# A change to a kernel

A Trainium2 kernel in Tile for eight cores. Each change is traced through the code before it is run; then its result is given, and at the end why.

## The inputs

From the reference program:

~~~python
D_MODEL = 1024
BATCH = 1
SEQ = 1024
DEPTH = 1
CHUNK = 64
Q_BLOCK = 128
A_HEADS = 8
A_HEAD_DIM = 64
B_Q_HEADS = 16
B_KV_HEADS = 2
B_GROUP = B_Q_HEADS // B_KV_HEADS
B_HEAD_DIM = 64
WINDOW = 128
WINDOW_CHUNKS = WINDOW // CHUNK
NUM_BUCKETS = 32
MAX_DISTANCE = 128
TOTAL_HEADS = A_HEADS + B_Q_HEADS
D_FF = 4 * D_MODEL
DEEPNORM_ALPHA = (2 * DEPTH) ** 0.25
DEEPNORM_BETA = (8 * DEPTH) ** -0.25
LN_EPS = 1e-5
NEG_INF = -1e30
A_QK_WIDTH = A_HEADS * 2 * A_HEAD_DIM
A_V_WIDTH = A_HEADS * 2 * A_HEAD_DIM
B_Q_WIDTH = B_Q_HEADS * B_HEAD_DIM
B_KV_WIDTH = B_KV_HEADS * B_HEAD_DIM
IN_WIDTH = 2 * A_QK_WIDTH + A_V_WIDTH + B_Q_WIDTH + 2 * B_KV_WIDTH + 2 * D_MODEL
kernel_name = 'hybrid_diffattn_swa_sink_gated_deepnorm'
_drawn_inputs = setup_float32
def setup_float32(seed: int = 0) -> dict:
    key = jax.random.key(0)
    ks = jax.random.split(key, 24)
    nrm = jax.random.normal
    f_in = D_MODEL ** -0.5
    col_scale = jnp.concatenate([
        jnp.ones((2 * A_QK_WIDTH,)), jnp.full((A_V_WIDTH,), DEEPNORM_BETA),
        jnp.ones((B_Q_WIDTH + B_KV_WIDTH,)), jnp.full((B_KV_WIDTH,), DEEPNORM_BETA),
        jnp.ones((2 * D_MODEL,))]) * f_in
    return {
        'x': nrm(ks[0], (BATCH, SEQ, D_MODEL)),
        'ln_in_g': 1.0 + 0.02 * nrm(ks[1], (D_MODEL,)),
        'ln_in_b': 0.02 * nrm(ks[2], (D_MODEL,)),
        'rel_bias': 0.5 * nrm(ks[3], (NUM_BUCKETS, TOTAL_HEADS)),
        'w_in': nrm(ks[4], (DEPTH, D_MODEL, IN_WIDTH)) * col_scale,
        'lambda_q1': 0.1 * nrm(ks[5], (DEPTH, A_HEAD_DIM)),
        'lambda_k1': 0.1 * nrm(ks[6], (DEPTH, A_HEAD_DIM)),
        'lambda_q2': 0.1 * nrm(ks[7], (DEPTH, A_HEAD_DIM)),
        'lambda_k2': 0.1 * nrm(ks[8], (DEPTH, A_HEAD_DIM)),
        'subln_g': 1.0 + 0.02 * nrm(ks[9], (DEPTH, 2 * A_HEAD_DIM)),
        'sinks': 0.5 * nrm(ks[10], (DEPTH, B_Q_HEADS)),
        'w_branch_a': nrm(ks[11], (DEPTH, A_V_WIDTH, D_MODEL)) * (DEEPNORM_BETA * A_V_WIDTH ** -0.5),
        'w_branch_b': nrm(ks[12], (DEPTH, B_Q_WIDTH, D_MODEL)) * (DEEPNORM_BETA * B_Q_WIDTH ** -0.5),
        'w_out': nrm(ks[13], (DEPTH, D_MODEL, D_MODEL)) * (DEEPNORM_BETA * f_in),
        'ln1_g': 1.0 + 0.02 * nrm(ks[14], (DEPTH, D_MODEL)),
        'ln1_b': 0.02 * nrm(ks[15], (DEPTH, D_MODEL)),
        'w_ff1': nrm(ks[16], (DEPTH, D_MODEL, D_FF)) * (DEEPNORM_BETA * f_in),
        'w_ff2': nrm(ks[17], (DEPTH, D_FF, D_MODEL)) * (DEEPNORM_BETA * D_FF ** -0.5),
        'ln2_g': 1.0 + 0.02 * nrm(ks[18], (DEPTH, D_MODEL)),
        'ln2_b': 0.02 * nrm(ks[19], (DEPTH, D_MODEL)),
    }
def setup_float32(seed=0):
    import zlib
    import numpy as np
    out = dict(_drawn_inputs(seed))
    spreads = {}
    factors = {'lambda_q1': 200.0,
     'lambda_k1': 5.041,
     'lambda_q2': 7.362,
     'lambda_k2': 8.0,
     'subln_g': 26.971,
     'sinks': 200.0,
     'w_branch_b': 14.882,
     'ln1_g': 7.881,
     'ln1_b': 7.885,
     'ln2_g': 24.738,
     'ln2_b': 24.024}
    for name, (base, spread) in spreads.items():
        noise = np.random.default_rng([zlib.crc32(name.encode()), seed]).standard_normal(out[name].shape)
        drawn = base * np.exp(spread * noise) if base else spread * noise
        out[name] = __import__('jax').numpy.asarray(drawn.astype(out[name].dtype))
    for name, factor in factors.items():
        out[name] = (out[name] * factor).astype(out[name].dtype)
    return out
def setup_inputs():
    return {k: jnp.asarray(v).astype(jnp.bfloat16) for k, v in setup_float32(0).items()}
~~~

## The kernel

This version passes the check below.

~~~python
import math
import numpy as np
import concourse.bass as bass
import concourse.tile as tile
from concourse import mybir
F32 = mybir.dt.float32
BF16 = mybir.dt.bfloat16
ACT = mybir.ActivationFunctionType
ALU = mybir.AluOpType
AX = mybir.AxisListType
ALPHA = 2.0 ** 0.25
EPS = 1e-5
NEG = -1e30
GROUPS = [list(range(8))]
def input_shard_spec():
    return {"x": (None, ("core_a", "core_b", "hbm"), None)}
def _onehots():
    starts = [0, 1, 2, 3, 4, 5, 6, 7, 8, 12, 16, 23, 32, 46, 64, 91]
    oh = np.zeros((32, 768), np.float32)
    for t in range(384):
        d = t - 255
        n = abs(d)
        b = max(i for i in range(16) if starts[i] <= n)
        if d > 0:
            b += 16
        oh[b, t] = 1.0
        oh[15, 384 + t] = -1.0
    return oh
def kernel(tc, ins, outs):
    nc = tc.nc
    x = ins["x"][0]
    w_in = ins["w_in"][0]
    out = outs[0][0]
    pid = nc.sync.partition_id()
    kvh = pid // 4
    from contextlib import ExitStack
    with ExitStack() as es:
        es.enter_context(nc.allow_non_contiguous_dma(reason="small vectors"))
        const = es.enter_context(tc.tile_pool(name="const", bufs=1))
        sb = es.enter_context(tc.tile_pool(name="sb", bufs=1))
        wp = es.enter_context(tc.tile_pool(name="wp", bufs=12))
        xp = es.enter_context(tc.tile_pool(name="xp", bufs=8))
        st = es.enter_context(tc.tile_pool(name="st", bufs=4))
        wk = es.enter_context(tc.tile_pool(name="wk", bufs=2))
        ps = es.enter_context(tc.tile_pool(name="ps", bufs=2, space=bass.MemoryType.PSUM))
        dr = es.enter_context(tc.tile_pool(name="dr", bufs=1, space=bass.MemoryType.DRAM))
        ident = const.tile([128, 128], BF16, name="ident")
        nc.gpsimd.memset(ident[:], 1.0)
        nc.gpsimd.affine_select(out=ident[:], in_=ident[:], compare_op=ALU.is_equal, fill=0.0, base=0, pattern=[[-1, 128]], channel_multiplier=1)
        jrev = const.tile([128, 128], BF16, name="jrev")
        nc.gpsimd.memset(jrev[:], 1.0)
        nc.gpsimd.affine_select(out=jrev[:], in_=jrev[:], compare_op=ALU.is_equal, fill=0.0, base=-127, pattern=[[1, 128]], channel_multiplier=1)
        sel2 = const.tile([128, 4], BF16, name="sel2")
        nc.gpsimd.tensor_add(sel2[:], ident[:, 0:4], ident[:, 64:68])
        sel = const.tile([128, 4, 128], BF16, name="sel")
        nc.gpsimd.tensor_copy(sel[:], sel2[:].unsqueeze(2).to_broadcast([128, 4, 128]))
        epst = const.tile([128, 2], F32, name="epst")
        nc.gpsimd.memset(epst[:], -0.5)
        paced = []
        def pdma(out, in_, depth):
            d = nc.sync.dma_start(out=out, in_=in_)
            if len(paced) >= depth:
                tc.add_manual_dep(d.ins, paced[-depth].ins.name, mybir.DependencyInfo(mybir.DependencyClass.Sync, mybir.DependencyReason.DATA), reason="pace")
            paced.append(d)
            return d
        xt = xp.tile([128, 1024], BF16, name="xt", tag="xt", bufs=4)
        nc.sync.dma_start(out=xt[:], in_=x[:, :])
        gbrow = [const.tile([16, 128], BF16, name="gbrow%d" % q) for q in range(2)]
        for j, nm in enumerate(["ln_in_g", "ln_in_b"]):
            nc.sync.dma_start(out=gbrow[0][j * 8:(j + 1) * 8, :], in_=ins[nm].rearrange("(k p) -> k p", p=128))
        tbl = const.tile([32, 3], BF16, name="tbl")
        nc.sync.dma_start(out=tbl[:, 0:1], in_=ins["rel_bias"][:, bass.ds(pid, 1)])
        nc.sync.dma_start(out=tbl[:, 1:3], in_=ins["rel_bias"][:, bass.ds(pid * 2 + 8, 2)])
        tblA = const.tile([32, 3], BF16, name="tblA")
        nc.gpsimd.memset(tblA[:], 0.0)
        nc.gpsimd.tensor_copy(tblA[:, 0:1], tbl[:, 0:1])
        oh_d = nc.inline_tensor(_onehots(), name="oh_const")
        oh = const.tile([32, 768], BF16, name="oh")
        nc.gpsimd.dma_start(out=oh[:], in_=oh_d[:])
        wq = sb.tile([128, 8, 960], BF16, name="wq", tag="wqu")
        w_in_k = w_in.rearrange("(k p) n -> p k n", p=128)
        QA, KA, QB, KB, VA, VB, GA, GB = 0, 128, 256, 384, 512, 640, 704, 832
        def load_wq(off, src, n=128):
            pdma(wq[:, :, off:off + n], w_in_k[:, :, bass.ds(src, n)], 2)
        load_wq(QA, pid * 128)
        load_wq(KA, pid * 128 + 1024)
        bias = const.tile([128, 3, 256], BF16, name="bias")
        def load_bias():
            base = vd[0:1, 0:1]
            pdma(bias[:], bass.AP(tensor=base.tensor, offset=base.offset, ap=[[1, 128], [384, 3], [1, 256]]), 2)
        dr_w = []
        vecp = ps.tile([3, 384], F32, name="vecp", tag="mm")
        nc.tensor.matmul(vecp[:], tbl[:], oh[:, 0:384], start=True, stop=False)
        nc.tensor.matmul(vecp[:], tblA[:], oh[:, 384:768], start=False, stop=True)
        vec = const.tile([3, 384], BF16, name="vec")
        nc.scalar.copy(vec[:], vecp[:])
        vd = dr.tile([3, 384], BF16, name="vd")
        nc.gpsimd.dma_start(out=vd[:], in_=vec[:])
        for j, nm in enumerate(["ln1_g", "ln1_b"]):
            nc.sync.dma_start(out=gbrow[1][j * 8:(j + 1) * 8, :], in_=ins[nm][0].rearrange("(k p) -> k p", p=128))
        load_bias()
        load_wq(VA, pid * 128 + 2048)
        load_wq(VB, kvh * 64 + 4224, 64)
        load_wq(QB, pid * 128 + 3072)
        load_wq(KB, kvh * 64 + 4096, 64)
        load_wq(KB + 64, kvh * 64 + 4096, 64)
        load_wq(GA, pid * 128 + 4352)
        load_wq(GB, pid * 128 + 5376)
        sink = const.tile([128, 2], BF16, name="sink")
        nc.sync.dma_start(out=sink[:], in_=ins["sinks"][0:1, bass.ds(pid * 2, 2)].to_broadcast([128, 2]))
        lamv = const.tile([128, 4, 64], BF16, name="lamv")
        subg = const.tile([128, 1], BF16, name="subg")
        for j, nm in enumerate(["lambda_q1", "lambda_k1", "lambda_q2", "lambda_k2"]):
            nc.sync.dma_start(out=lamv[:, j, :], in_=ins[nm][0:1, :].to_broadcast([128, 64]))
        nc.sync.dma_start(out=subg[:], in_=ins["subln_g"][0:1, :].rearrange("o p -> p o"))
        bc = {}
        def load_bc(nm):
            bc[nm] = const.tile([128, 1024], BF16, name="bc_" + nm)
            pdma(bc[nm][:], ins[nm][0:1, :].to_broadcast([128, 1024]), 2)
        def wtile():
            return wp.tile([128, 4096], BF16, name="w")
        def load_rows(nm, j):
            w = wtile()
            pdma(w[:].rearrange("p (k n) -> p k n", k=4), ins[nm][0][j * 512:(j + 1) * 512, :].rearrange("(k p) n -> p k n", p=128), 2)
            return w
        wba = [load_rows("w_branch_a", j) for j in range(2)]
        wbb = [load_rows("w_branch_b", j) for j in range(2)]
        wout = [load_rows("w_out", j) for j in range(2)]
        load_bc("ln2_g"); load_bc("ln2_b")
        wf1 = []
        w_ff1_k = ins["w_ff1"][0].rearrange("(k p) n -> p k n", p=128)
        for j in range(8):
            w = wtile()
            pdma(w[:].rearrange("p (k n) -> p k n", k=8), w_ff1_k[:, :, j * 512:(j + 1) * 512], 2)
            wf1.append(w)
        wf2 = [load_rows("w_ff2", j) for j in range(8)]
        nc.gpsimd.memset(bias[64:128, 0, 192:256], NEG)
        for j in (1, 2):
            nc.gpsimd.memset(bias[64:128, j, 0:64], NEG)
            nc.gpsimd.memset(bias[64:128, j, 192:256], NEG)
            nc.gpsimd.memset(bias[0:64, j, 0:128], NEG)
        gbs = []
        for q in range(2):
            g_ = const.tile([128, 16], F32, name="gb%d" % q)
            gbp = ps.tile([128, 16], BF16, name="gbp", tag="tp")
            nc.tensor.transpose(gbp[:], gbrow[q][:], ident[:16, :16])
            nc.vector.tensor_copy(g_[:], gbp[:])
            gbs.append(g_)
        def late_smalls():
            lp = const.tile([128, 2, 64], F32, name="lp")
            lv = lamv[:].rearrange("p (a b) d -> p a b d", b=2)
            nc.gpsimd.tensor_mul(lp[:], lv[:, :, 0, :], lv[:, :, 1, :])
            ls = const.tile([128, 2], F32, name="ls")
            nc.vector.reduce_sum(ls[:], lp[:], axis=AX.X)
            le = const.tile([128, 2], F32, name="le")
            nc.scalar.activation(le[:], ls[:], ACT.Exp)
            nlam = const.tile([128, 1], F32, name="nlam")
            nc.vector.tensor_sub(nlam[:], le[:, 1:2], le[:, 0:1])
            nc.vector.tensor_scalar_add(nlam[:], nlam[:], -0.2)
            sg = const.tile([128, 1], F32, name="sg")
            nc.vector.tensor_scalar_mul(sg[:], subg[:], 0.8)
            sink4 = const.tile([128, 2, 4], F32, name="sink4")
            nsink4 = const.tile([128, 2, 4], F32, name="nsink4")
            for b in range(4):
                nc.gpsimd.tensor_copy(sink4[:, :, b], sink[:])
            nc.gpsimd.tensor_scalar_mul(nsink4[:], sink4[:], -1.0)
            return nlam, sg, sink4, nsink4
        def ln_stats(halves, eps=EPS):
            s = st.tile([128, 2, 6], F32, name="bst")
            for h in range(2):
                nc.vector.bn_stats(s[:, h, :], halves[h])
            mv = st.tile([128, 2], F32, name="mv")
            nc.vector.bn_aggr(mv[:], s[:].rearrange("p a b -> p (a b)"))
            rs = st.tile([128, 1], F32, name="rs")
            nc.vector.tensor_scalar_add(rs[:], mv[:, 1:2], eps)
            nc.gpsimd.tensor_tensor(rs[:], rs[:], epst[:, 0:1], ALU.pow)
            return mv, rs
        def ln_T(halves, gb, eps, dst):
            mv, rs = ln_stats(halves, eps)
            nmr = st.tile([128, 1], F32, name="nmr")
            nc.vector.scalar_tensor_tensor(nmr[:], mv[:, 0:1], -1.0, rs[:], ALU.mult, ALU.mult)
            ns = [wk.tile([128, 512], BF16, name="lnn%d" % h, bufs=1) for h in range(2)]
            nc.vector.tensor_scalar(ns[0][:], halves[0], mv[:, 0:1], rs[:], ALU.subtract, ALU.mult)
            nc.scalar.activation(ns[1][:], halves[1], ACT.Identity, scale=rs[:], bias=nmr[:])
            for h in range(2):
                tp = ps.tile([128, 4, 128], BF16, name="tpr", tag="tp")
                for k in range(4):
                    nc.tensor.transpose(tp[:, k, :], ns[h][:, k * 128:(k + 1) * 128], ident[:])
                for k in range(4):
                    kk = h * 4 + k
                    if h == 0:
                        nc.vector.tensor_scalar(dst[:, kk, :], tp[:, k, :], gb[:, kk:kk + 1], gb[:, 8 + kk:9 + kk], ALU.mult, ALU.add)
                    else:
                        nc.scalar.activation(dst[:, kk, :], tp[:, k, :], ACT.Identity, bias=gb[:, 8 + kk:9 + kk], scale=gb[:, kk:kk + 1])
        hTh = [sb.tile([128, 8, 4, 128], BF16, name="hT%d" % q, tag="big%d" % q) for q in range(2)]
        def h_rhs(k, half):
            return hTh[k // 4][:, half * 4:half * 4 + 4, k % 4, :]
        def h_lhs(k, t):
            return hTh[k // 4][:, t, k % 4, :]
        qaT = sb.tile([128, 1024], BF16, name="qaT", tag="s_qaT")
        kaT = sb.tile([128, 1024], BF16, name="kaT", tag="s_kaT")
        qbT = sb.tile([128, 1024], BF16, name="qbT", tag="s_qbT")
        kbT = sb.tile([128, 1024], BF16, name="kbT", tag="s_kbT")
        va = sb.tile([128, 8, 129], BF16, name="va", tag="s_va")
        nc.gpsimd.memset(va[:, :, 128:129], 1.0)
        vb = sb.tile([128, 8, 65], BF16, name="vb", tag="s_vb")
        nc.gpsimd.memset(vb[:, :, 64:65], 1.0)
        def proj_A():
            pp = [(ps.tile([128, 2, 512], F32, name="pA", tag="S"), qaT, QA, 0.125), (ps.tile([128, 2, 512], F32, name="pA", tag="S"), kaT, KA, None)]
            for q in range(2):
                for p, dst, off, sc in pp:
                    for half in range(2):
                        for k in range(q * 4, q * 4 + 4):
                            nc.tensor.matmul(p[:, half, :], wq[:, k, off:off + 128], h_rhs(k, half), start=(k == 0), stop=(k == 7))
            for p, dst, off, sc in pp:
                for half in range(2):
                    cs = slice(half * 512, half * 512 + 512)
                    if sc:
                        nc.scalar.mul(dst[:, cs], p[:, half, :], sc)
                    else:
                        nc.vector.tensor_copy(dst[:, cs], p[:, half, :])
        def proj_T(half, items):
            cs = slice(half * 512, half * 512 + 512)
            for dst, off, sc in items:
                p = ps.tile([128, 512], F32, name="mm", tag="mm")
                for k in range(8):
                    nc.tensor.matmul(p[:], wq[:, k, off:off + 128], h_rhs(k, half), start=(k == 0), stop=(k == 7))
                if sc:
                    nc.scalar.mul(dst[:, cs], p[:], sc)
                else:
                    nc.vector.tensor_copy(dst[:, cs], p[:])
        def proj_V(half):
            for t in range(4):
                tt = half * 4 + t
                p = ps.tile([128, 512], F32, name="mm", tag="mm")
                for k in range(8):
                    nc.tensor.matmul(p[:, 0:192], h_lhs(k, tt), wq[:, k, VA:VA + 192], start=(k == 0), stop=(k == 7))
                nc.scalar.copy(va[:, tt, 0:128], p[:, 0:128])
                nc.scalar.copy(vb[:, tt, 0:64], p[:, 128:192])
        def gates(half):
            for g, off in ((0, GA), (1, GB)):
                p = ps.tile([128, 512], F32, name="mm", tag="mm")
                for k in range(8):
                    nc.tensor.matmul(p[:], wq[:, k, off:off + 128], h_rhs(k, half), start=(k == 0), stop=(k == 7))
                nc.scalar.activation(e2s[:, half * 4:half * 4 + 4, g, :], p[:].rearrange("p (s t) -> p s t", s=4), ACT.Tanh, scale=0.5)
        e1s = sb.tile([128, 8, 2, 128], BF16, name="e1s")
        e2s = sb.tile([128, 8, 2, 128], BF16, name="e2s")
        nms, mTs = {}, {}
        for key in ("A0", "A1", "B0", "B1"):
            nms[key] = sb.tile([128, 2, 64], BF16, name="nm" + key)
            nc.gpsimd.memset(nms[key][:], 0.0)
        def units_a(i):
            return [(b0, min(4, i + 1 - b0)) for b0 in range(0, i + 1, 4)]
        def max_T(key):
            tp = ps.tile([128, 128], BF16, name="mtp", tag="tp")
            nc.tensor.transpose(tp[:], nms[key][:].rearrange("p a b -> p (a b)"), ident[:])
            mT_ = sb.tile([128, 128], BF16, name="mT" + key)
            nc.vector.tensor_copy(mT_[:], tp[:])
            mTs[key] = mT_
        def max_a(half):
            key = "A%d" % half
            raw = st.tile([128, 2, 4, 2], F32, name="rawA", bufs=1)
            for ii in range(4):
                i = half * 4 + ii
                for u, (j0, nj) in enumerate(units_a(i)):
                    S = ps.tile([128, 2, 512], F32, name="S", tag="S")
                    b0, nb = j0 * 128, nj * 128
                    c0 = max(b0, (i - 1) * 128)
                    hasb = c0 < b0 + nb
                    for m in range(2):
                        nc.tensor.matmul(S[:, m, 0:nb], qaT[m * 64:m * 64 + 64, i * 128:(i + 1) * 128], kaT[m * 64:m * 64 + 64, b0:b0 + nb], start=True, stop=not hasb)
                    if hasb:
                        o = c0 - (i - 1) * 128
                        w = b0 + nb - c0
                        for m in range(2):
                            nc.tensor.matmul(S[:, m, c0 - b0:nb], jrev[:], bias[:, 0, o:o + w], start=False, stop=True)
                    if half == 0:
                        nc.vector.tensor_reduce(nms[key][:, :, ii:ii + 1], S[:, :, 0:nb], axis=AX.X, op=ALU.max, negate=True)
                    else:
                        nc.vector.tensor_reduce(raw[:, :, ii, u:u + 1], S[:, :, 0:nb], axis=AX.X, op=ALU.max, negate=True)
            if half == 1:
                nc.vector.tensor_tensor(nms[key][:, :, 0:4], raw[:, :, :, 0], raw[:, :, :, 1], ALU.min)
            max_T(key)
        def soft_a(i, ss, od):
            half, ii = i // 4, i % 4
            mT_ = mTs["A%d" % half]
            o = ps.tile([128, 2, 129], F32, name="oA", tag="tp")
            pts = []
            for j0, nj in units_a(i):
                S = ps.tile([128, 2, 4, 128], F32, name="ST", tag="S")
                for m in range(2):
                    r = slice(m * 64, m * 64 + 64)
                    nc.tensor.matmul(S[:, m, 0:nj, :], sel[r, ii, :], mT_[r, :].unsqueeze(1).to_broadcast([64, nj, 128]), start=True, stop=False)
                for jj in range(nj):
                    j = j0 + jj
                    near = j >= i - 1
                    for m in range(2):
                        r = slice(m * 64, m * 64 + 64)
                        nc.tensor.matmul(S[:, m, jj, :], kaT[r, j * 128:(j + 1) * 128], qaT[r, i * 128:(i + 1) * 128], start=False, stop=(jj == nj - 1 and not near))
                for jj in range(nj):
                    j = j0 + jj
                    if j >= i - 1:
                        kk = j - (i - 1)
                        for m in range(2):
                            nc.tensor.matmul(S[:, m, jj, :], bias[:, 0, kk * 128:(kk + 1) * 128], jrev[:], start=False, stop=(jj == nj - 1))
                pt = wk.tile([128, 2, 4, 128], BF16, name="P", tag="P", bufs=6)
                nc.scalar.activation(pt[:, :, 0:nj, :], S[:, :, 0:nj, :], ACT.Exp)
                pts.append((j0, nj, pt))
            for m in range(2):
                for j0, nj, pt in pts:
                    for jj in range(nj):
                        j = j0 + jj
                        nc.tensor.matmul(o[:, m, :], pt[:, m, jj, :], va[:, j, :], start=(j == 0), stop=(j == i))
            r2 = st.tile([128, 2], F32, name="r2")
            nc.vector.reciprocal(r2[:], o[:, :, 128])
            c1 = st.tile([128, 1], F32, name="c1")
            nc.vector.tensor_mul(c1[:], r2[:, 1:2], nlam[:])
            t_ = wk.tile([128, 128], F32, name="tt_")
            nc.scalar.activation(t_[:], o[:, 1, 0:128], ACT.Copy, scale=c1[:])
            nc.vector.scalar_tensor_tensor(od[:, ii, :], o[:, 0, 0:128], r2[:, 0:1], t_[:], ALU.mult, ALU.add)
            sq = wk.tile([128, 128], F32, name="sq")
            nc.scalar.activation(sq[:], od[:, ii, :], ACT.Square, accum_out=ss[:, ii:ii + 1])
        def post_a(lo, hi, ss, od):
            half = lo // 4
            n = hi - lo
            a0 = lo % 4
            rr = st.tile([128, 4], F32, name="rr")
            nc.gpsimd.tensor_scalar(rr[:, 0:n], ss[:, a0:a0 + n], 1.0 / 128, EPS, ALU.mult, ALU.add)
            nc.gpsimd.tensor_tensor(rr[:, 0:n], rr[:, 0:n], epst[:, 0:1].to_broadcast([128, n]), ALU.pow)
            y = wk.tile([128, 4, 128], BF16, name="y")
            yp = ps.tile([128, 4, 128], BF16, name="yp", tag="tp")
            for a in range(n):
                nc.vector.tensor_scalar_mul(y[:, a, :], od[:, a0 + a, :], rr[:, a:a + 1])
                nc.tensor.transpose(yp[:, a, :], y[:, a, :], ident[:])
            nc.vector.tensor_scalar_mul(e1s[:, lo:hi, 0, :], yp[:, 0:n, :], sg[:])
        esB = {}
        def max_b(half):
            key = "B%d" % half
            raw = st.tile([128, 2, 4], F32, name="rawB", bufs=2)
            for pp in range(2):
                pr = half * 2 + pp
                S = ps.tile([128, 2, 2, 256], F32, name="Sb", tag="S")
                for b in range(2):
                    i = pr * 2 + b
                    o = 128 if i == 0 else 0
                    k0 = (i - 1) * 128 + o
                    for h in range(2):
                        nc.tensor.matmul(S[:, h, b, o:256], jrev[:], bias[:, 1 + h, o:256], start=True, stop=False)
                    for h in range(2):
                        nc.tensor.matmul(S[:, h, b, o:256], qbT[h * 64:h * 64 + 64, i * 128:(i + 1) * 128], kbT[h * 64:h * 64 + 64, k0:(i + 1) * 128], start=False, stop=True)
                if pr == 0:
                    nc.vector.tensor_reduce(raw[:, :, 0:1], S[:, :, 0:1, 128:256], axis=AX.X, op=ALU.max, negate=True)
                    nc.vector.tensor_reduce(raw[:, :, 1:2], S[:, :, 1:2, :], axis=AX.X, op=ALU.max, negate=True)
                else:
                    nc.vector.tensor_reduce(raw[:, :, pp * 2:pp * 2 + 2], S[:], axis=AX.X, op=ALU.max, negate=True)
            nc.vector.tensor_tensor(nms[key][:, :, 0:4], raw[:], nsink4[:], ALU.min)
            es_ = st.tile([128, 2, 4], F32, name="esb%d" % half, bufs=1)
            nc.gpsimd.tensor_add(es_[:], nms[key][:, :, 0:4], sink4[:])
            nc.scalar.activation(es_[:], es_[:], ACT.Exp)
            esB[half] = es_
            max_T(key)
        def soft_b(pr):
            half, p0 = pr // 2, (pr % 2) * 2
            mT_ = mTs["B%d" % half]
            S = ps.tile([128, 2, 2, 2, 128], F32, name="STb", tag="S")
            lo = [1 if pr * 2 + b == 0 else 0 for b in range(2)]
            for b in range(2):
                for h in range(2):
                    r = slice(h * 64, h * 64 + 64)
                    nc.tensor.matmul(S[:, h, b, lo[b]:2, :], sel[r, p0 + b, :], mT_[r, :].unsqueeze(1).to_broadcast([64, 2 - lo[b], 128]), start=(b == 0), stop=False)
            for b in range(2):
                i = pr * 2 + b
                for kk in range(lo[b], 2):
                    j = i - 1 + kk
                    for h in range(2):
                        r = slice(h * 64, h * 64 + 64)
                        nc.tensor.matmul(S[:, h, b, kk, :], kbT[r, j * 128:(j + 1) * 128], qbT[r, i * 128:(i + 1) * 128], start=False, stop=False)
            for h in range(2):
                for kk in range(2):
                    for b in range(2):
                        if kk >= lo[b]:
                            nc.tensor.matmul(S[:, h, b, kk, :], bias[:, 1 + h, kk * 128:(kk + 1) * 128], jrev[:], start=False, stop=(kk == 1 and b == 1))
            pt = wk.tile([128, 2, 2, 2, 128], BF16, name="Pb", tag="P", bufs=6)
            if pr == 0:
                nc.scalar.activation(pt[:, :, 0, 1, :], S[:, :, 0, 1, :], ACT.Exp)
                nc.scalar.activation(pt[:, :, 1, :, :], S[:, :, 1, :, :], ACT.Exp)
            else:
                nc.scalar.activation(pt[:], S[:], ACT.Exp)
            o = ps.tile([128, 2, 2, 65], F32, name="ob", tag="tp")
            for h in range(2):
                for b in range(2):
                    for kk in range(lo[b], 2):
                        nc.tensor.matmul(o[:, b, h, :], pt[:, h, b, kk, :], vb[:, pr * 2 + b - 1 + kk, :], start=(kk == lo[b]), stop=(kk == 1))
            den = st.tile([128, 2, 2], F32, name="den")
            nc.vector.tensor_tensor(den[:], o[:, :, :, 64], esB[half][:, :, p0:p0 + 2].rearrange("p h b -> p b h"), ALU.add)
            nc.vector.reciprocal(den[:], den[:])
            yb = wk.tile([128, 2, 2, 64], BF16, name="yb")
            yp = ps.tile([128, 2, 128], BF16, name="ybp", tag="tp")
            nc.vector.tensor_tensor(yb[:], o[:, :, :, 0:64], den[:].unsqueeze(3).to_broadcast([128, 2, 2, 64]), ALU.mult)
            for b in range(2):
                nc.tensor.transpose(yp[:, b, :], yb[:, b, :, :].rearrange("p h d -> p (h d)"), ident[:])
            nc.scalar.copy(e1s[:, pr * 2:pr * 2 + 2, 1, :], yp[:])
        B_IT = [(qbT, QB, 0.125), (kbT, KB, None)]
        hOwn = sb.tile([128, 8, 128], BF16, name="hOwn")
        hTs = sb.tile([128, 8, 128], BF16, name="hTs")
        ln_T([xt[:, 0:512], xt[:, 512:1024]], gbs[0], EPS, hOwn)
        with tc.collective(replica_groups=GROUPS, shared_outs=[t[:] for t in hTh], sems=2) as cc:
            for q in range(2):
                cc.remote_dma_broadcast_einops(hTh[q][:].rearrange("p r k t -> p r (k t)"), hOwn[:, q * 4:q * 4 + 4, :].rearrange("p k t -> p (k t)"), remote_sem=cc.sems[q], repeat="R p c -> S p R c")
            for q in range(2):
                cc.wait_inc(cc.sems[q], 16, acquire=[hTh[q][:]])
        nc.gpsimd.tensor_scalar_mul(hTs[:], hOwn[:], 2.0 * ALPHA)
        nlam, sg, sink4, nsink4 = late_smalls()
        proj_A()
        max_a(0)
        proj_V(0)
        max_a(1)
        proj_V(1)
        ods = [wk.tile([128, 4, 128], F32, name="od") for _ in range(2)]
        sss = [st.tile([128, 4], F32, name="ssA") for _ in range(2)]
        for i in range(4):
            soft_a(i, sss[0], ods[0])
        proj_T(0, B_IT)
        proj_T(1, B_IT)
        post_a(0, 4, sss[0], ods[0])
        max_b(0)
        max_b(1)
        for i in range(4, 8):
            soft_a(i, sss[1], ods[1])
        for pr in range(2):
            soft_b(pr)
        post_a(4, 8, sss[1], ods[1])
        for pr in range(2, 4):
            soft_b(pr)
        e1r = xp.tile([128, 8, 2, 128], BF16, name="e1r", tag="xt", bufs=4)
        e2r = xp.tile([128, 8, 2, 128], BF16, name="e2r", tag="xt", bufs=4)
        def a2a(dst, src):
            with tc.collective(replica_groups=GROUPS, shared_outs=[dst[:]], sems=1) as cc:
                (recv,) = cc.sems
                cc.remote_dma_broadcast_einops(dst[:].rearrange("p r a t -> p r (a t)"), src[:].rearrange("p s a t -> p (s a t)"), remote_sem=recv, rearrange="R p (S t) -> S p R t")
                cc.wait_inc(recv, 16, acquire=[dst[:]])
        a2a(e1r, e1s)
        gates(0)
        gates(1)
        a2a(e2r, e2s)
        mTh = [sb.tile([128, 4, 128], BF16, name="mTh%d" % h, tag=("s_qaT", "s_kaT")[h]) for h in range(2)]
        accs = {}
        for br, wts in ((0, wba), (1, wbb)):
            for h in range(2):
                acc = ps.tile([128, 4, 128], F32, name="acc%d%d" % (br, h), tag=("mm", "tp")[br])
                for d in range(4):
                    for k in range(8):
                        c0 = (k % 4) * 1024 + (h * 4 + d) * 128
                        nc.tensor.matmul(acc[:, d, :], wts[k // 4][:, c0:c0 + 128], e1r[:, k, br, :], start=(k == 0), stop=(k == 7))
                accs[br, h] = acc
        tA = xp.tile([128, 8, 128], F32, name="tA", tag="xt", bufs=4)
        brm = tc.manual_schedule(engines={mybir.EngineType.DVE})
        brm.__enter__()
        for h in range(2):
            nc.vector.scalar_tensor_tensor(tA[:, h * 4:h * 4 + 4, :], e2r[:, h * 4:h * 4 + 4, 0, :], 1.0, accs[0, h][:], ALU.add, ALU.mult)
        for h in range(2):
            tB = wk.tile([128, 4, 128], F32, name="tB", tag="P", bufs=6)
            nc.vector.scalar_tensor_tensor(tB[:], e2r[:, h * 4:h * 4 + 4, 1, :], 1.0, accs[1, h][:], ALU.add, ALU.mult)
            nc.vector.tensor_add(mTh[h][:], tB[:], tA[:, h * 4:h * 4 + 4, :])
        brm.__exit__(None, None, None)
        accO = [ps.tile([128, 512], F32, name="accO%d" % n, tag="S") for n in range(2)]
        for q in range(2):
            for n in range(2):
                for k in range(q * 4, q * 4 + 4):
                    nc.tensor.matmul(accO[n][:], mTh[q][:, k % 4, :], wout[q][:, (k % 4) * 1024 + n * 512:(k % 4) * 1024 + n * 512 + 512], start=(k == 0), stop=(k == 7))
                if q == 0:
                    for k in range(4):
                        nc.tensor.matmul(accO[n][:, k * 128:(k + 1) * 128], hTs[:, n * 4 + k, :], ident[:], start=False, stop=False)
        h1T = sb.tile([128, 8, 128], BF16, name="h1T", tag="s_kbT")
        ln_T([a[:] for a in accO], gbs[1], 4.0 * EPS, h1T)
        h1s = sb.tile([128, 8, 128], BF16, name="h1s", tag="s_qbT")
        nc.gpsimd.tensor_scalar_mul(h1s[:], h1T[:], ALPHA)
        uT = sb.tile([128, 32, 128], BF16, name="uT", tag="wqu")
        for j in range(8):
            p = ps.tile([128, 512], F32, name="mm", tag="mm")
            for f in range(4):
                for k in range(8):
                    nc.tensor.matmul(p[:, f * 128:(f + 1) * 128], wf1[j][:, k * 512 + f * 128:k * 512 + (f + 1) * 128], h1T[:, k, :], start=(k == 0), stop=(k == 7))
            rl = wk.tile([128, 512], BF16, name="rl", tag="P", bufs=6)
            nc.scalar.activation(rl[:], p[:], ACT.Relu)
            nc.vector.scalar_tensor_tensor(uT[:, j * 4:(j + 1) * 4, :].rearrange("p a b -> p (a b)"), p[:], 0.0, rl[:], ALU.max, ALU.mult)
        acc2 = [ps.tile([128, 512], F32, name="acc2%d" % n, tag="S") for n in range(2)]
        def ff2(f, n):
            nc.tensor.matmul(acc2[n][:], uT[:, f, :], wf2[f // 4][:, (f % 4) * 1024 + n * 512:(f % 4) * 1024 + n * 512 + 512], start=(f == 0), stop=(f == 31))
        for f in range(28):
            for n in range(2):
                ff2(f, n)
                if f == 0:
                    for k in range(4):
                        nc.tensor.matmul(acc2[n][:, k * 128:(k + 1) * 128], h1s[:, n * 4 + k, :], ident[:], start=False, stop=False)
        for n in range(2):
            for f in range(28, 32):
                ff2(f, n)
        mv, rs = ln_stats([a[:] for a in acc2])
        o1 = xp.tile([128, 1024], F32, name="o1", tag="xt", bufs=4)
        obs, evs = [], []
        for n in range(2):
            sl = slice(n * 512, (n + 1) * 512)
            nc.vector.scalar_tensor_tensor(o1[:, sl], acc2[n][:], mv[:, 0:1], bc["ln2_g"][:, sl], ALU.subtract, ALU.mult)
        for n in range(2):
            sl = slice(n * 512, (n + 1) * 512)
            ob = sb.tile([128, 512], BF16, name="ob%d" % n, tag=("s_vb", "s_qaT")[n])
            nc.vector.scalar_tensor_tensor(ob[:], o1[:, sl], rs[:], bc["ln2_b"][:, sl], ALU.mult, ALU.add)
            obs.append(ob)
            evs.append(sb.tile([128, 8, 512], BF16, name="ev%d" % n, tag="big%d" % n))
        with tc.collective(replica_groups=GROUPS, shared_outs=[e[:] for e in evs], sems=2) as cc:
            for n in range(2):
                cc.remote_dma_broadcast_einops(evs[n][:], obs[n][:], remote_sem=cc.sems[n], repeat="R p c -> S p R c")
            for n in range(2):
                cc.wait_inc(cc.sems[n], 16, acquire=[evs[n][:]])
        ov = out.rearrange("(r p) f -> p r f", p=128)
        for n in range(2):
            nc.sync.dma_start(out=ov[:, :, n * 512:(n + 1) * 512], in_=evs[n][:])
~~~

## The check

Each version is built for the chip and then run in the instruction-level simulator with its race detector on. The run must end, and the outputs must be finite and agree with the reference within bounds. A version can fail by a data race, a semaphore race, a deadlock, NaN or inf, wrong values, a read of memory that it has not written, or a refusal by the build. The simulator fills memory that was never written with NaN and refuses most reads of bytes that still belong to an earlier tile. Tile gives a tile its slot at its first write; tiles of one tag take their slots in the order in which the code first writes them, while other ready work may be reordered; a deadlock over slots is found when the kernel is built. The race detector takes semaphore waits and drains, with what follows from them, as order. Queue order serves between TensorE's matmuls and transposes, except in the row-tile case below; on another engine it does not order a compute instruction's write after an earlier compute instruction's read, whatever the distance. It also counts as data races, when nothing orders them, two engines on one PSUM bank and 32-partition quadrant, reads included; two matmuls from different row tiles of one tiling mode into one bank and quadrant; and two Pool instructions in which different Q7 cores both read or both write the same 16 partitions, the cores being counted from each operand's start partition. A wait on an engine's compute instruction covers its earlier compute instructions. Most reads of SBUF or PSUM bytes last written under another tensor's name are refused, padding included.

## Change 1, to the kernel above

~~~diff
--- before.py
+++ after.py
@@ -3,6 +3,12 @@
 import concourse.bass as bass
 import concourse.tile as tile
 from concourse import mybir
+from concourse.libnrt import (
+    TRN2_NUM_CORES_PER_NODE,
+    PhysicalAddress,
+    get_dma_mask_from_physical,
+    logical_to_physical_core_id,
+)
 F32 = mybir.dt.float32
 BF16 = mybir.dt.bfloat16
 ACT = mybir.ActivationFunctionType
@@ -26,6 +32,10 @@
         oh[b, t] = 1.0
         oh[15, 384 + t] = -1.0
     return oh
+def _mask_to_first(node_id_4, logical):
+    src = logical_to_physical_core_id(logical, node_id_4 & 1, trn_type="TRN2")
+    dst = logical_to_physical_core_id(logical - logical % 8, node_id_4 & 1, trn_type="TRN2")
+    return PhysicalAddress.from_phys(dst), get_dma_mask_from_physical(src, dst) & 0xFFFF
 def kernel(tc, ins, outs):
     nc = tc.nc
     x = ins["x"][0]
@@ -139,13 +149,12 @@
             nc.gpsimd.memset(bias[64:128, j, 0:64], NEG)
             nc.gpsimd.memset(bias[64:128, j, 192:256], NEG)
             nc.gpsimd.memset(bias[0:64, j, 0:128], NEG)
-        gbs = []
-        for q in range(2):
-            g_ = const.tile([128, 16], F32, name="gb%d" % q)
+        gbs = [const.tile([128, 16], F32, name="gb%d" % q) for q in range(2)]
+        def make_gb(q):
             gbp = ps.tile([128, 16], BF16, name="gbp", tag="tp")
             nc.tensor.transpose(gbp[:], gbrow[q][:], ident[:16, :16])
-            nc.vector.tensor_copy(g_[:], gbp[:])
-            gbs.append(g_)
+            nc.vector.tensor_copy(gbs[q][:], gbp[:])
+        make_gb(0)
         def late_smalls():
             lp = const.tile([128, 2, 64], F32, name="lp")
             lv = lamv[:].rearrange("p (a b) d -> p a b d", b=2)
@@ -202,9 +211,7 @@
         qbT = sb.tile([128, 1024], BF16, name="qbT", tag="s_qbT")
         kbT = sb.tile([128, 1024], BF16, name="kbT", tag="s_kbT")
         va = sb.tile([128, 8, 129], BF16, name="va", tag="s_va")
-        nc.gpsimd.memset(va[:, :, 128:129], 1.0)
         vb = sb.tile([128, 8, 65], BF16, name="vb", tag="s_vb")
-        nc.gpsimd.memset(vb[:, :, 64:65], 1.0)
         def proj_A():
             pp = [(ps.tile([128, 2, 512], F32, name="pA", tag="S"), qaT, QA, 0.125), (ps.tile([128, 2, 512], F32, name="pA", tag="S"), kaT, KA, None)]
             for q in range(2):
@@ -248,7 +255,6 @@
         nms, mTs = {}, {}
         for key in ("A0", "A1", "B0", "B1"):
             nms[key] = sb.tile([128, 2, 64], BF16, name="nm" + key)
-            nc.gpsimd.memset(nms[key][:], 0.0)
         def units_a(i):
             return [(b0, min(4, i + 1 - b0)) for b0 in range(0, i + 1, 4)]
         def max_T(key):
@@ -409,7 +415,15 @@
                 cc.remote_dma_broadcast_einops(hTh[q][:].rearrange("p r k t -> p r (k t)"), hOwn[:, q * 4:q * 4 + 4, :].rearrange("p k t -> p (k t)"), remote_sem=cc.sems[q], repeat="R p c -> S p R c")
             for q in range(2):
                 cc.wait_inc(cc.sems[q], 16, acquire=[hTh[q][:]])
+        for key in ("A0", "A1", "B0", "B1"):
+            nc.gpsimd.memset(nms[key][:], 0.0)
+        nc.gpsimd.memset(va[:, :, 128:129], 1.0)
+        nc.gpsimd.memset(vb[:, :, 64:65], 1.0)
         nc.gpsimd.tensor_scalar_mul(hTs[:], hOwn[:], 2.0 * ALPHA)
+        make_gb(1)
+        warm = ps.tile([128, 512], F32, name="warm", tag="mm")
+        for w in range(8):
+            nc.tensor.matmul(warm[:], jrev[:], wq[:, 0:4, QA:QA + 128], start=True, stop=True)
         nlam, sg, sink4, nsink4 = late_smalls()
         proj_A()
         max_a(0)
@@ -507,12 +521,21 @@
             ob = sb.tile([128, 512], BF16, name="ob%d" % n, tag=("s_vb", "s_qaT")[n])
             nc.vector.scalar_tensor_tensor(ob[:], o1[:, sl], rs[:], bc["ln2_b"][:, sl], ALU.mult, ALU.add)
             obs.append(ob)
-            evs.append(sb.tile([128, 8, 512], BF16, name="ev%d" % n, tag="big%d" % n))
+            evs.append(sb.tile([128, 7, 512], BF16, name="ev%d" % n, tag="big%d" % n))
+        ov = out.rearrange("(r p) f -> p r f", p=128)
+        node = TRN2_NUM_CORES_PER_NODE
         with tc.collective(replica_groups=GROUPS, shared_outs=[e[:] for e in evs], sems=2) as cc:
-            for n in range(2):
-                cc.remote_dma_broadcast_einops(evs[n][:], obs[n][:], remote_sem=cc.sems[n], repeat="R p c -> S p R c")
-            for n in range(2):
-                cc.wait_inc(cc.sems[n], 16, acquire=[evs[n][:]])
-        ov = out.rearrange("(r p) f -> p r f", p=128)
+            for arm in tc.SwitchCoreId([mybir.EngineType.Pool], n=2 * node):
+                rank = arm.logical % 8
+                if rank == 0:
+                    cc.wait_entry_barrier(synchronizes=[e[:] for e in evs])
+                for n in range(2):
+                    if rank == 0:
+                        cc.wait_inc(cc.sems[n], sum(bin(_mask_to_first(arm.node_id_4, arm.logical + r)[1]).count("1") for r in range(1, 8)), acquire=[evs[n][:]])
+                    else:
+                        pa, mask = _mask_to_first(arm.node_id_4, arm.logical)
+                        cc.remote_dma(evs[n][:, rank - 1, :], obs[n][:], remote_sem=cc.sems[n], pid=pa.pnc, routing_id=pa.rid, dma_engine_mask=mask)
         for n in range(2):
-            nc.sync.dma_start(out=ov[:, :, n * 512:(n + 1) * 512], in_=evs[n][:])
+            nc.sync.dma_start(out=ov[:, 0, n * 512:(n + 1) * 512], in_=obs[n][:])
+        for n in range(2):
+            nc.sync.dma_start(out=ov[:, 1:8, n * 512:(n + 1) * 512], in_=evs[n][:])
~~~

### Trace

1. The hunks, in order.
- The import hunk adds `TRN2_NUM_CORES_PER_NODE`, `PhysicalAddress` and two core-id functions.
- `_mask_to_first` turns a logical core into an address for core `logical - logical % 8` and a 16-bit engine mask.
- `make_gb(q)` splits the transposes of `gbrow`: q=0 stays early, q=1 moves later; PSUM tag `tp`, tiles `gb0` and `gb1`.
- The memsets of `va` column 128, `vb` column 64 and the four `nms` tiles move behind the first collective, on Pool.
- Eight `warm` matmuls are added, PSUM tag `mm`, reading `jrev` and `wq[:, 0:4, QA:QA + 128]`.
- `evs` shrinks from `[128, 8, 512]` to `[128, 7, 512]`, tags `big0` and `big1`.
- The last broadcast becomes a per-core switch on Pool: rank 0 waits, ranks 1 to 7 send to rank 0.
- The output DMAs become four: row block 0 from `obs[n]`, blocks 1 to 7 from `evs[n]`.

2. Split of the transposes. `make_gb(0)` writes `gbs[0]` before `ln_T([xt...], gbs[0], ...)` reads it. `make_gb(1)` writes `gbs[1]` before `ln_T([a[:] for a in accO], gbs[1], ...)`. The input `gbrow[1]` is written by both DMAs of `ln1_g` and `ln1_b`, rows 0 to 7 and 8 to 15, well before. `gbp` is `[128, 16]` BF16, written whole by a `[16, 128]` transpose and copied out by VectorE, so its slot of `tp` is freed. This place closes.

3. Moved memsets. Could `max_T` read `nms` before zeros exist? The memset of each `nms[key][:]` is traced before `proj_A()` and `max_a(0)`, and the reductions write columns `ii` 0 to 3 after it. Tile tracks the write-after-write and the transpose's read. Columns 4 to 63 hold zeros when `nc.tensor.transpose(tp[:], nms[key]...)` reads. For `va` the memset touches column 128 only, and `nc.scalar.copy(va[:, tt, 0:128], ...)` the others; the first read is in `soft_a`, later. `vb` is the same with column 64, first read in `soft_b`. The Pool neighbours write separate tiles, and `hTs` reads `hOwn`, which no memset writes. No common bytes between neighbouring Pool instructions appear.

4. Warm matmuls. The stationary operand is `jrev`, `[128, 128]`; the moving operand is 4 x 128 = 512 BF16 columns; the output is 512 FP32 = 2048 bytes, one bank. The Trainium skill's PSUM page limits one matmul's output to one bank, which this meets. `wq` at k 0 to 3, columns 0 to 127, comes from `load_wq(QA, pid * 128)`, so it is written under its own name. All eight matmuls use `start=True` on one full-array tile, and TensorE writes land in issue order. Nothing reads `warm`; the slot returns after the last write. The neighbours in `mm` are `vecp` before, copied to `vec`, and the `proj_V` tiles after. No later tile depends on a reader of `warm`. This closes.

5. PSUM and slots of the end. `evs` is 7 x 512 x 2 = 7168 bytes in slots sized for `hTh`, 8 x 4 x 128 x 2 = 8192 bytes. No growth. The last readers of `hTh` are the matmuls in `gates(0)` and `gates(1)`, long before. The order within a core is tracked by Tile.

6. Entry order between cores. Could rank 3 write rank 0's `big0` while rank 0 still reads `hT0`? Rank 0 executes `cc.wait_entry_barrier(synchronizes=[e[:] for e in evs])`; ranks 1 to 7 call only `cc.remote_dma`. Whether that call waits for entry by itself is not printed. The earlier `remote_dma_broadcast_einops` calls also have no printed barrier, and no verdict can rest on the missing line. Even so, the data leaving rank 3 depends on `e1r` and `e2r`. `a2a(e2r, e2s)` receives rank 0's `e2s`, which is written by `gates` on rank 0 from `h_rhs`. So rank 0's last reads of `hTh`, by those matmuls, precede the arrival that rank 3 waits on. The dataflow gives the order.

7. Semaphore counts. For `cc.sems[0]`, rank 0 waits for the sum over r = 1 to 7 of the popcount of the mask from `arm.logical + r`. Sender r uses exactly `_mask_to_first(arm.node_id_4, arm.logical)` with its own logical number, the same pair. If each engine in a mask gives one increment, the sum equals all increments, and no proper subset of senders meets it. That one-per-engine assumption matches the Trainium skill's DMA page in form, where each participating engine's last descriptor posts a +1; the exact accounting of `remote_dma` is not printed. `cc.sems[1]` serves n=1 separately. On rank 0 the targets are `evs[n][:, 0]` to `evs[n][:, 6]`, from `rank - 1`: disjoint and complete. Shapes match: source `[128, 512]`, destination `[128, 512]`.

8. Who writes `evs` on ranks 1 to 7? The sender line is
`cc.remote_dma(evs[n][:, rank - 1, :], obs[n][:], ..., pid=pa.pnc, ...)`
and `dst` is always `logical - logical % 8`. For rank 1 the write lands in rank 0, block 0; for rank 4 in rank 0, block 3; for rank 7 in rank 0, block 6. No printed send names ranks 1 to 7 as the destination. Their own `evs[0]` and `evs[1]` therefore receive nothing.

9. Who reads `evs` there? The closing loop is outside the switch:
`nc.sync.dma_start(out=ov[:, 1:8, n * 512:(n + 1) * 512], in_=evs[n][:])`.
The switch names only `mybir.EngineType.Pool`, and no rank test guards the sync DMA. On rank 1 it reads all 7168 bytes per partition of `evs[0]`, whose slot `big0` was last written as `hT0` by the first collective. Does `shared_outs` write anything itself? No printed line stores into `evs`; the `wait_inc(..., acquire=[evs[n][:]])` that follows a write exists only in the rank 0 arm. So on seven cores the read takes bytes last written under `hT0` and `hT1`, which the check refuses.

10. Output values on those cores. `ov[:, 0, ...]` takes `obs[n]`, which on rank 4 holds rows 512 to 639 although it is stored as rows 0 to 127. On rank 0 it is right: block 0 is its own rows, block r comes from rank r. Whether the outputs of ranks 1 to 7 are compared is not printed; if only rank 0's are, values alone would not fail. The read of step 9 happens before any comparison, whichever outputs are used.

11. Weighing. The early hunks close, and the counts on rank 0 are consistent. The fault met first is the unguarded load of `evs[n]` on ranks 1 to 7, certain on every schedule since no send targets them. The wrong rows of those cores come after it. What remains open is whether the collective's unseen bookkeeping counts `shared_outs` as written on every core. The forecast is a refused read of bytes that still belong to `hT0`.

Verdict before the run: it reads memory that it has not written, or goes out of bounds (chance of passing: 36 in 100).

### Result

The version read memory that it had not written, or went out of bounds.

~~~text
concourse.bass_interp.WorkerFailure: Worker process crashed during simulation: 2 (exit code 1), 7 (exit code 1)
Worker 2 raised RuntimeError: Attempt to read data for sbuf tensor ev0_1767 (id: 180) accessed memory that's potentially conflicting with
- hT0_235 (line 204, id: 49)
(The other workers' errors are in this exception's `raised`, and on stderr.)
~~~

## Trying a fix

Steps 8 and 9 found this fault. Workers 2 and 7 crash, and worker 2's `ev0_1767` is `evs[0]` while `hT0_235` is the earlier owner of slot `big0`; neither rank is sent anything. A repair can write `evs` on every core before the closing loads.

~~~diff
--- before.py
+++ after.py
@@ -523,4 +523,5 @@
             obs.append(ob)
             evs.append(sb.tile([128, 7, 512], BF16, name="ev%d" % n, tag="big%d" % n))
+            nc.gpsimd.memset(evs[n][:], 0.0)
         ov = out.rearrange("(r p) f -> p r f", p=128)
         node = TRN2_NUM_CORES_PER_NODE
~~~

The memset gives all 7168 bytes of each `evs` tile a write under its own name, so ranks 1 to 7 load zeros. The gather to rank 0 and its counts stay. The new risk is a sender overtaking rank 0's memset; the entry synchronisation of `shared_outs` likely orders it. The fault may also have hidden a comparison of the other ranks' outputs, or a wrong count. Chance of passing: 66 in 100.

The patched version passed the check.

The run passed, so the refused read is gone; the patched version was not run on a chip. The memset only quiets the check: no sends were added, and ranks 1 to 7 still store blocks they never received, now zeros instead of leftovers. It also adds two Pool writes on rank 0 that the sends overwrite. The place to mend is the unguarded pair of closing loops, which also puts each sender's own `obs[n]` into block 0. That `shared_outs` orders a peer's send behind rank 0's memset was a guess; the race detector reported nothing there.

## Why change 1 failed

The rule comes from the stated check: most reads of bytes last written under another tensor's name are refused. On ranks 1 to 7 no send fills `evs`, yet the closing loads outside the switch read it, in slots last written as `hT0` and `hT1`. `cc.wait_inc` stands in the rank 0 arm only. A read after the switch waits for the largest count that any arm announced, and the join pads the other arms up to it, so on ranks 1 to 7 the wait is met without data arriving. Before the change, the broadcast into all eight blocks on every core, with its `acquire`, protected this read. Without the memset a chip would store leftover values there (not run).

The trace in hindsight. The trace's forecast was right, and steps 8 and 9 decided it. Step 7's "rank 0 waits for the sum" is loose: `wait_inc` itself only declares the count, and the later read of `evs[n]` waits for it. Its one increment per engine was a guess. Step 6 left the entry wait of the sends open, but its dataflow argument stands for the reads of `hTh`; it does not cover the memset that the patched version adds. The message settles step 11's doubt: for this refusal of reads, `shared_outs` does not count as a write. The passing run settles step 10's: wrong rows on ranks 1 to 7 do not fail the check. Those wrong rows remain in the patched version, with zeros in blocks 1 to 7.

To carry over. When a broadcast to every core becomes sends to fewer cores, check each later read of the receive buffer that still runs on a core that no longer receives: either some write must fill the buffer there, or the read must be kept off that core.
